# A change to a kernel

A Trainium2 kernel in raw Bass. Each change is traced through the code before it is run; then its result is given, and at the end why.

## The inputs

From the reference program:

~~~python
D_MODEL = 1024
BATCH = 1
SEQ = 512
DEPTH = 1
HEAD_DIM = 64
ROPE_THETA = 10000.0
Q_BLOCK = 128
A_HEADS = 8
A_WIDTH = A_HEADS * HEAD_DIM
A_KV_RANK = 128
A_IDX_HEADS = 4
A_IDX_DIM = 64
A_TOPK_MAX = 256
B_HEADS = 8
B_GROUPS = 2
B_REP = B_HEADS // B_GROUPS
B_WIDTH = B_HEADS * HEAD_DIM
B_KV_WIDTH = B_GROUPS * HEAD_DIM
B_CMP_STRIDE = 16
B_CMP_LEN = 2 * B_CMP_STRIDE
B_CMP_HIDDEN = 256
B_SLC_LEN = 64
B_SLC_TOP = 16
B_WINDOW = 512
D_FF = 2816
MIX_IN_WIDTH = (A_WIDTH + A_KV_RANK + A_IDX_HEADS * A_IDX_DIM + A_IDX_DIM + A_IDX_HEADS
                + B_WIDTH + 6 * B_KV_WIDTH + 3 * B_HEADS + 2 * D_MODEL)
N_MOD = 9
ALPHA = (2.0 * DEPTH) ** 0.25
BETA = (8.0 * DEPTH) ** -0.25
LN_EPS = 1e-5
NEG = -1e30
FORCE_BONUS = 1e4
kernel_name = "hybrid_dsa_nsa_macaron_deepnorm_adaln"
_drawn_inputs = setup_inputs
def setup_inputs(seed: int = 0) -> dict:
    key = jax.random.key(seed)
    ks = jax.random.split(key, 32)
    L = DEPTH
    def w(k, shape, fan_in, scale=1.0):
        return jax.random.normal(k, (L,) + shape, jnp.float32) * (scale * fan_in ** -0.5)
    def gain(k, n):
        return 1.0 + 0.02 * jax.random.normal(k, (L, n), jnp.float32)
    def bias(k, shape):
        return 0.02 * jax.random.normal(k, (L,) + shape, jnp.float32)
    D = D_MODEL
    return {
        "x": jax.random.normal(ks[0], (BATCH, SEQ, D), jnp.float32),
        "c": jax.random.normal(ks[1], (BATCH, D), jnp.float32),
        "w_ada": w(ks[2], (D, N_MOD * D), D),
        "b_ada": bias(ks[3], (N_MOD * D,)),
        "ffn1_w_in": w(ks[4], (D, 2 * D_FF), D),
        "ffn1_w_out": w(ks[5], (D_FF, D), D_FF, BETA),
        "ln1_g": gain(ks[6], D),
        "ln1_b": bias(ks[7], (D,)),
        "w_mix_in": w(ks[8], (D, MIX_IN_WIDTH), D),
        "kv_norm_g": gain(ks[9], A_KV_RANK),
        "w_kv_up": w(ks[10], (A_KV_RANK, 2 * HEAD_DIM), A_KV_RANK),
        "cmp_pe_k": 0.1 * jax.random.normal(ks[11], (L, B_CMP_LEN, HEAD_DIM), jnp.float32),
        "cmp_w1_k": w(ks[12], (B_CMP_LEN * HEAD_DIM, B_CMP_HIDDEN), B_CMP_LEN * HEAD_DIM),
        "cmp_w2_k": w(ks[13], (B_CMP_HIDDEN, HEAD_DIM), B_CMP_HIDDEN),
        "cmp_pe_v": 0.1 * jax.random.normal(ks[14], (L, B_CMP_LEN, HEAD_DIM), jnp.float32),
        "cmp_w1_v": w(ks[15], (B_CMP_LEN * HEAD_DIM, B_CMP_HIDDEN), B_CMP_LEN * HEAD_DIM),
        "cmp_w2_v": w(ks[16], (B_CMP_HIDDEN, HEAD_DIM), B_CMP_HIDDEN),
        "w_br_a": w(ks[17], (A_WIDTH, D), A_WIDTH),
        "w_br_b": w(ks[18], (B_WIDTH, D), B_WIDTH),
        "w_mix_out": w(ks[19], (D, D), D, BETA),
        "ln2_g": gain(ks[20], D),
        "ln2_b": bias(ks[21], (D,)),
        "ffn2_w_in": w(ks[22], (D, 2 * D_FF), D),
        "ffn2_w_out": w(ks[23], (D_FF, D), D_FF, BETA),
        "ln3_g": gain(ks[24], D),
        "ln3_b": bias(ks[25], (D,)),
    }
def setup_inputs(seed=0):
    import zlib
    import numpy as np
    out = dict(_drawn_inputs(seed))
    spreads = {}
    factors = {'b_ada': 4.503,
     'ln1_g': 2.684,
     'ln1_b': 2.769,
     'kv_norm_g': 8.0,
     'cmp_pe_k': 8.0,
     'cmp_w1_k': 3.404,
     'cmp_w2_k': 3.312,
     'cmp_pe_v': 8.0,
     'ln2_g': 7.89,
     'ln2_b': 7.405,
     'ln3_g': 8.082,
     'ln3_b': 8.003}
    for name, (base, spread) in spreads.items():
        noise = np.random.default_rng([zlib.crc32(name.encode()), seed]).standard_normal(out[name].shape)
        drawn = base * np.exp(spread * noise) if base else spread * noise
        out[name] = __import__('jax').numpy.asarray(drawn.astype(out[name].dtype))
    for name, factor in factors.items():
        out[name] = (out[name] * factor).astype(out[name].dtype)
    return out
~~~

## The kernel

This version passes the check below. Parts that the changes do not touch are left out, as marked.

~~~python
from contextlib import ExitStack
import concourse.bass as bass
from concourse import mybir
F32 = mybir.dt.float32
F32R = mybir.dt.float32r
BF16 = mybir.dt.bfloat16
ACT = mybir.ActivationFunctionType
ALU = mybir.AluOpType
AX = mybir.AxisListType.X
P = 128
S = 512
D = 1024
DC = D // P
FF = 2816
FC = FF // P
HD = 64
QB = S // P
NH = 8
HC = NH * HD // P
NI = 4
# ... lines 21 to 24 left out
TAKEN = -3e38
NMOD = 9
NADA = NMOD * DC
NC = 31
CW = 32
CL2 = 16
UW = DC * P
OUT_UNITS = 3
FFN_UNITS = 2 * FC + OUT_UNITS * DC
MIX0 = FFN_UNITS
N_ROPE = 12
N_MIX = 18
N_GATE = 2 * DC
BR0 = MIX0 + N_MIX + N_GATE
MO0 = BR0 + DC
FFN2 = MO0 + DC
UNITS = FFN2 + FFN_UNITS
RAW = 4
SPLIT = 2
CREDIT = 2
# ... lines 45 to 51 stand in the diff
C_ID, C_CAUSAL, C_CMP, C_VALID = 0, P, 2 * P, 2 * P + QB * CW
C_N = C_VALID + QB
M_W2K, M_W2V, M_WK, M_WV, M_PEK, M_PEV = 0, 256, 384, 512, 576, 608
M_N = 640
def batch(q):
    return max(1, S // (P * (q + 1)))
# ... lines 58 to 86 stand in the diff
            return stack.enter_context(nc.sbuf_tensor(name, shape, dt))
        def sem(name):
            return ctx.enter_context(nc.semaphore(name))
        xa = sb("xa", [P, DC, S])
        raw = [sb(f"raw{i}", [P, UW]) for i in range(RAW)]
        w_hi = [sb(f"w_hi{i}", [P, UW], F32R) for i in range(SPLIT)]
        w_lo = [sb(f"w_lo{i}", [P, UW], F32R) for i in range(SPLIT)]
        tmp = [sb(f"tmp{i}", [P, S]) for i in range(8)]
        vec = sb("vec", [P, V_N])
        con = sb("con", [P, C_N])
# ... lines 97 to 106 left out
        gb = sb("gb", [P, QB, 3 * NH])
        kcmp = sb("kcmp", [P, 2, CW])
        vbd = sb("vbd", [P, 2, 4 * HD])
        sums = sb("sums", [P, QB, 4, NH])
        fac = sb("fac", [P, 4, NH])
        nmax = sb("nmax", [P, 4, 4])
        nmax_c = sb("nmax_c", [P, NH])
        ub = [tmp[0], tmp[1], tmp[6], tmp[7]]
        max8 = sb("max8", [P, 3, 8])
        with ExitStack() as use_u:
            u_hi = sb("u_hi", [P, DC, S], F32R, use_u)
            u_lo = sb("u_lo", [P, DC, S], F32R, use_u)
# ... lines 119 to 125 stand in the diff
            ada_first = sb("ada_first", [P, ADA_FIRST, D], F32, use_start)
        with ExitStack() as use_ffn:
            h_hi = sb("h_hi", [P, FC, S], F32R, use_ffn)
            h_lo = sb("h_lo", [P, FC, S], F32R, use_ffn)
            ada = [sb(f"ada{i}", [P, D], F32, use_ffn) for i in range(ADA_RING)]
            c_act = sb("c_act", [P, D], F32, use_ffn)
# ... lines 132 to 141 stand in the diff
        sb("rest_of_masks", [P, 64])
        gates = sb("gates", [P, N_GATE, S])
        w1 = gates[:, :, :].rearrange("p a b -> p (a b)").rearrange("p (t l n) -> p t l n", t=2, l=CL2)
        with ExitStack() as early:
            ki2 = sb("ki2", [P, S], F32, early)
            small = sb("small", [P, S], F32, early)
            kvl = sb("kvl", [P, S], F32, early)
            kvsq = sb("kvsq", [P, S], F32, early)
            kc = sb("kc", [P, S], F32, early)
            vc = sb("vc", [P, S], F32, early)
            vs_t = sb("vs_t", [P, S], F32, early)
            vw_t = sb("vw_t", [P, S], F32, early)
            cmp_in = [sb(f"cmp_in{t}", [P, CL2, 2, NC], F32, early) for t in range(2)]
            hid_k = sb("hid_k", [P, 2, 2, CW], F32, early)
            hid_v = sb("hid_v", [P, 2, 2, 4, CW], F32, early)
            cs_tab = sb("cs_tab", [P, 2, S], F32, early)
            acc = [sb(f"acc{q}", [P, P * (q + 1)], F32, early) for q in range(1, QB)]
# ... lines 159 to 166 stand in the diff
        cmp_mask = con[:, C_CMP:C_VALID].rearrange("p (q c) -> p q c", q=QB)
        cos, sin = cs_tab[:, 0, :], cs_tab[:, 1, :]
        w2k = smw[:, M_W2K:M_W2V].rearrange("p (a b) -> p a b", a=2)
        w2v = smw[:, M_W2V:M_WK].rearrange("p (a b) -> p a b", a=2)
        pe_tab = [smw[:, o:o + 32].rearrange("p (a l) -> p a l", a=2) for o in (M_PEK, M_PEV)]
        c_loaded, vec_loaded, con_loaded = sem("c_loaded"), sem("vec_loaded"), sem("con_loaded")
        rope_loaded, w1_loaded = sem("rope_loaded"), sem("w1_loaded")
        raw_loaded = [sem(f"raw_loaded{i}") for i in range(RAW)]
        chunk_loaded = [sem(f"chunk_loaded{k}") for k in range(DC)]
        ada_loaded = [sem(f"ada_loaded{i}") for i in range(ADA_RING)]
        hi_ready, lo_ready = sem("hi_ready"), sem("lo_ready")
        units_done = sem("units_done")
        consts_ready = sem("consts_ready")
        c_ready, ada_done = sem("c_ready"), sem("ada_done")
        silu_done, hmul_done, hh_done, h_ready = sem("silu_done"), sem("hmul_done"), sem("hh_done"), sem("h_ready")
        z_done, sq_done, added_done = sem("z_done"), sem("sq_done"), sem("added_done")
        centred, t_ready = sem("centred"), sem("t_ready")
        sum_ready, stats_done = sem("sum_ready"), sem("stats_done")
        mean_ready, mean2_ready = sem("mean_ready"), sem("mean2_ready")
        var_ready, std_ready = sem("var_ready"), sem("std_ready")
        ub_ready, uh_ready, u_ready, xa_ready = sem("ub_ready"), sem("uh_ready"), sem("u_ready"), sem("xa_ready")
        mix_evac, rope_done = sem("mix_evac"), sem("rope_done")
        ms_done, kv_std, kvn_ready = sem("ms_done"), sem("kv_std"), sem("kvn_ready")
        small_turned, small_read = sem("small_turned"), sem("small_read")
        logits_done, relu_done, acc_done = sem("logits_done"), sem("relu_done"), sem("acc_done")
        kv_done, kv_read = sem("kv_done"), sem("kv_read")
        v_turned, v_read = sem("v_turned"), sem("v_read")
        cmp_in_ready, hid_done, hid_ready = sem("cmp_in_ready"), sem("hid_done"), sem("hid_ready")
# ... lines 195 to 202 stand in the diff
        final_ready, stored = sem("final_ready"), sem("stored")
        dve_step = sem("dve_step")
        key_pieces = [(0, k_a[:, :], slice(0, P), slice(0, P))]
        for g in range(2):
            for at in (0, HD):
                for n in range(2):
                    rows = slice(g * HD, (g + 1) * HD)
                    key_pieces.append((1 + 2 * n + g, roped[rows, 6 + n, :], rows, slice(at, at + HD)))
        def query_pieces(m, q):
            pieces = []
            for r in range(2):
                rows = slice(r * HD, (r + 1) * HD)
                src = roped[rows, (2, 8)[m]:(2, 8)[m] + 4, q * P:(q + 1) * P]
                heads = slice(r, NH, 2) if m == 0 else slice(r * 4, r * 4 + 4)
# ... lines 217 to 222 stand in the diff
            def load_unit(slot, u):
                src = stream[bass.ts(u, 1), :, :].rearrange("a p n -> (a p) n")
                sp.dma_start(raw[slot][:, :], src).then_inc(raw_loaded[slot], 16)
            def load_ada(slot, b):
                src = w_ada_t[bass.ts(b, 1), :, :].rearrange("a p n -> (a p) n")
                sp.dma_start(ada[slot][:, :], src).then_inc(ada_loaded[slot], 16)
            def units(first, count, with_ada=False):
                with sp.Fori(0, count // RAW) as it:
                    for k in range(RAW):
                        sp.wait_ge(lo_ready, it * RAW + (first + k - RAW + 1))
# ... lines 233 to 275 left out
        def _(pool):
# ... lines 277 to 294 left out
            for first in (2, 8):
                q = roped[:, first:first + 4, :]
                nc.gpsimd.tensor_scalar(q, q, HD ** -0.5, 0.0, ALU.mult, ALU.add).then_inc(q_scaled, 1)
            def queries_lo(m, q):
                for r, (src, hi, lo) in enumerate(query_pieces(m, q)):
                    pool.wait_ge(q_hi_done, 4 * q + 2 * m + r + 1)
                    nc.gpsimd.tensor_tensor(lo, src, hi.bitcast(F32), ALU.subtract).then_inc(q_ready, 1)
                    pool.wait_ge(q_ready, 4 * q + 2 * m + r + 1)
            pool.wait_ge(q_scaled, 2)
            for m in range(2):
                queries_lo(m, 0)
            for n, (j, src, rows, to) in enumerate(key_pieces):
                pool.wait_ge(k_hi_done, len(key_pieces))
# ... lines 308 to 316 stand in the diff
        def _(pe):
            def unit(u, slot, groups):
                pe.wait_ge(lo_ready, u + 1)
                at = 0
                for psum, x_hi, x_lo, chunks, first, last in groups:
                    for n, k in enumerate(chunks):
                        w = slice(at * P, (at + 1) * P)
                        one, end = first and n == 0, last and n == len(chunks) - 1
                        nc.tensor.matmul(psum, w_hi[slot][:, w], x_hi[:, k, :], start=one, stop=False)
                        nc.tensor.matmul(psum, w_hi[slot][:, w], x_lo[:, k, :], start=False, stop=False)
                        mm = nc.tensor.matmul(psum, w_lo[slot][:, w], x_hi[:, k, :], start=False, stop=end)
                        at += 1
                mm.then_inc(units_done, 1)
            def first_pair(u, psums, ready, count, x_hi=u_hi, x_lo=u_lo):
                pe.wait_ge(lo_ready, u + 2)
                for k in range(DC):
                    pe.wait_ge(ready, count + k + 1)
                    w = slice(k * P, (k + 1) * P)
                    for i, psum in enumerate(psums):
# ... lines 336 to 338 left out
                        mm = nc.tensor.matmul(psum, w_lo[slot][:, w], x_hi[:, k, :], start=False, stop=k == DC - 1)
# ... lines 340 to 381 left out
                    mm = nc.tensor.matmul(bank[6 + n][:, :], ones_d[:, :], of, start=part == "sums", stop=part != "sums")
# ... lines 383 to 420 left out
            for t in range(2):
                pe.wait_ge(cmp_in_ready, 4 * (t + 1))
                for hc in range(2):
                    for l in range(CL2):
                        mm = nc.tensor.matmul(bank[t][:, hc * 64:hc * 64 + 2 * NC], w1[:, t, l, hc * P:(hc + 1) * P],
# ... lines 426 to 430 left out
            for hc in range(2):
                mm = nc.tensor.matmul(bank[4][:, :2 * CW], w2k[:, hc, :],
# ... lines 433 to 435 left out
            for g in range(2):
                for hc in range(2):
                    mm = nc.tensor.matmul(bank[5][:, g * HD:(g + 1) * HD],
                                          hid_v[:, hc, g, :, :].rearrange("p r i -> p (r i)"), w2v[:, hc, :],
                                          start=hc == 0, stop=hc == 1)
            mm.then_inc(cmp_done, 1)
            pe.wait_ge(kv_read, 2)
            pe.wait_ge(v_cut, 1)
            with pe.Fori(0, N_GATE // 2) as it:
                for b in range(2):
                    pe.wait_ge(gate_done, it * 2 + (b + 1))
# ... lines 447 to 457 stand in the diff
                        mm = nc.tensor.matmul(heads[:, c, :, :], roped[:, 8 + c, q * P:(q + 1) * P],
                                              kcmp[:, :, :].rearrange("p g i -> p (g i)"), start=True, stop=True)
                    mm.then_inc(s_done, 1)
                    return
                if h == 0 and kind != "w":
                    pe.wait_ge(q_ready, 4 * q + 2 * (1 + (kind == "s")))
                for hh in range(h, h + batch(q)):
                    to = ps[:, (hh - h) * keys:(hh - h + 1) * keys]
                    j = 0 if kind == "a" else (1 if kind == "s" else 3) + hh // 4
                    query = q_cut[int(kind != "a")][:, hh, :]
                    nc.tensor.matmul(to, query, k_hi[:, j, :keys], start=True, stop=False)
                    nc.tensor.matmul(to, query, k_lo[:, j, :keys], start=False, stop=False)
                    if kind == "a" and q:
                        pe.wait_ge(mask_ready, q)
                        mm = nc.tensor.matmul(to, ident_b[:, :], mask_a[q - 1][:, :], start=False, stop=True)
                    else:
                        mm = nc.tensor.matmul(to[:, keys - P:], ident_b[:, :], causal_b[:, :], start=False, stop=True)
# ... lines 475 to 537 stand in the diff
                    unit(it * 2 + (BR0 + b), b,
                         [(bank[2 * b + m][:, :], y_hi[m], y_lo[m], range(HC), True, True) for m in range(2)])
            first_pair(MO0, (bank[4][:, :], bank[5][:, :]), m_ready, 0, m_hi, m_lo)
            with pe.Fori(0, DC // 2 - 1) as it:
                for b in range(2):
                    pe.wait_ge(z_done, it * 2 + (DC + b + 1 + CREDIT))
# ... lines 544 to 548 left out
        def _(act):
            def copy(to, of, scale=1.0):
                return nc.scalar.activation(to, of, ACT.Copy, scale=scale)
# ... lines 552 to 556 left out
            def unit_hi(u):
                if u < UNITS:
                    act.wait_ge(raw_loaded[u % RAW], 16 * (u // RAW + 1))
                    act.wait_ge(units_done, u + 1)
                    copy(w_hi[u % SPLIT][:, :], raw[u % RAW][:, :]).then_inc(hi_ready, 1)
# ... lines 562 to 654 left out
            turned = bank[3][:, :].rearrange("p (q f) -> p q f", q=QB)
            copy(wi[:, :, :], turned[:, :, HD:HD + NI], scale=NI ** -0.5).then_inc(small_read, 1)
            nc.scalar.activation(gb[:, :, :], turned[:, :, HD + NI:HD + NI + 3 * NH], ACT.Sigmoid).then_inc(small_read, 1)
# ... lines 658 to 663 left out
                    act.wait_ge(rope_done, N_ROPE + 3)
                nc.scalar.activation(tmp[n % 2][:, :P * (q + 1)], bank[4 + n % 2][:, :P * (q + 1)], ACT.Relu)\
                    .then_inc(relu_done, 1)
# ... lines 667 to 676 stand in the diff
                for hc in range(2):
                    hid = bank[t][:, hc * 64:hc * 64 + 2 * NC].rearrange("p (g i) -> p g i", g=2)
                    if t == 0:
# ... lines 680 to 686 left out
            for g in range(2):
                rows = slice(g * HD, (g + 1) * HD)
# ... lines 689 to 694 left out
            def queries_hi(m, q):
                for src, hi, _ in query_pieces(m, q):
                    copy(hi, src).then_inc(q_hi_done, 1)
            def keys_hi(pieces):
                for j, src, rows, to in pieces:
                    copy(k_hi[to, j, :], src).then_inc(k_hi_done, 1)
            beside = [lambda: keys_hi(key_pieces[1:5]), lambda: keys_hi(key_pieces[5:]),
                      lambda: queries_hi(0, 0), lambda: queries_hi(1, 0)]
            for b in range(4):
                unit_hi(MIX0 + N_MIX + b + 2)
                act.wait_ge(units_done, MIX0 + N_MIX + b + 1 + CREDIT)
                nc.scalar.activation(gates[:, b, :], bank[6 + b % 2][:, :], ACT.Sigmoid).then_inc(gate_done, 1)
                if b == 2:
                    act.wait_ge(q_scaled, 2)
                if b == 3:
# ... lines 710 to 762 stand in the diff
                copy(m_hi[:, c, :], tmp[c % 2][:, :]).then_inc(mh_done, 1)
            squares(DC, MO0, 1, lambda c: (aff[:, 2, c:c + 1], aff[:, 3, c:c + 1]))
            norm(1, FFN2 + 1)
# ... lines 766 to 768 left out
            for k in range(DC):
                act.wait_ge(t_ready, 3 * DC + k + 1)
                nc.scalar.activation(xa[:, k, :], xa[:, k, :], ACT.Identity, scale=vec[:, V_LN + 4 * DC + k:V_LN + 4 * DC + k + 1],
                                     bias=vec[:, V_LN + 5 * DC + k:V_LN + 5 * DC + k + 1]).then_inc(final_ready, 1)
        @block.vector
        def _(dve):
            count, turn = [0], [None]
            def mark(instruction):
                instruction.then_inc(dve_step, 1)
                count[0] += 1
            def hold():
                dve.wait_ge(dve_step, count[0] if turn[0] is None else turn[0][0] * turn[0][1] + count[0])
            def step(instruction):
                mark(instruction)
                hold()
            tt = nc.vector.tensor_tensor
# ... lines 785 to 789 left out
            def unit_lo(u):
                if u < UNITS:
                    lo_at(u, None, 0, 0)
# ... lines 793 to 926 left out
            for t, src in enumerate((kc, vc)):
# ... lines 928 to 932 left out
                for par in range(2):
                    for g in range(2):
                        rows = slice(g * HD, (g + 1) * HD)
                        x = src[rows, :].rearrange("p (i l a) -> p a l i", i=S // 16, l=8, a=2)
                        for half in range(2):
                            dst = cmp_in[t][par * HD:(par + 1) * HD, half * 8:(half + 1) * 8, g, :]
                            pe_v = pe_tab[t][rows, par, half * 8:(half + 1) * 8].unsqueeze(2).to_broadcast([HD, 8, NC])
                            add = tt(dst, x[:, par, :, half:half + NC], pe_v, ALU.add)
# ... lines 941 to 947 left out
            for n in range((QB - 1) * NI):
# ... lines 949 to 951 left out
                if h == 0:
                    nc.vector.tensor_scalar(a, r, wi[:, q, h:h + 1], None, ALU.mult).then_inc(acc_done, 1)
                else:
                    dve.wait_ge(acc_done, n)
                    nc.vector.scalar_tensor_tensor(out=a, in0=r, scalar=wi[:, q, h:h + 1], in1=a,
                                                   op0=ALU.mult, op1=ALU.add).then_inc(acc_done, 1)
            dve.wait_ge(acc_done, (QB - 1) * NI)
            for q in range(1, QB):
                last = acc[q - 1][:, q * P:]
                step(tt(last, last, causal, ALU.add))
# ... lines 962 to 1006 stand in the diff
                step(tt(cmp_s[:, :, :], ps[:, :NH * CW].rearrange("p (h c) -> p h c", h=NH), mask, ALU.add))
# ... lines 1008 to 1068 stand in the diff
                dve.wait_ge(units_done, CREDIT + BR0 + c + 1)
                tt(tmp[b][:, :], bank[2 * b][:, :], gates[:, c, :], ALU.mult)
                tt(tmp[2 + b][:, :], bank[2 * b + 1][:, :], gates[:, DC + c, :], ALU.mult).then_inc(merge_done, 1)
                dve.wait_ge(merge_done, CREDIT + c + 1)
                tt(tmp[b][:, :], tmp[b][:, :], tmp[2 + b][:, :], ALU.add).then_inc(mf_ready, 1)
                dve.wait_ge(mh_done, c + 1)
                tt(m_lo[:, c, :], tmp[b][:, :], m_hi[:, c, :].bitcast(F32), ALU.subtract).then_inc(m_ready, 1)
# ... lines 1076 to 1093 left out
        first = np.stack([a, b], 1).reshape(2 * FC, P, UW)
# ... lines 1095 to 1098 left out
    cut = np.cumsum([NH * HD, P, NI * HD, HD, NI, NH * HD, 6 * P, 3 * NH, 2 * D])
    qa, kv, qi, ki, wi, qb, kv6, gb, gm = np.split(w, cut[:-1], axis=1)
    small = np.concatenate([ki, wi, gb, np.zeros((D, P - HD - NI - 3 * NH), w.dtype)], 1)
    pairs = np.arange(NH).reshape(2, NH // 2).T.ravel()
# ... lines 1103 to 1160 left out
~~~

## The check

Each version is built for the chip and then run in the instruction-level simulator with its race detector on. The run must end, and the outputs must be finite and agree with the reference within bounds. A version can fail by a data race, a semaphore race, a deadlock, NaN or inf, wrong values, a read of memory that it has not written, or a refusal by the build. The simulator fills memory that was never written with NaN and refuses most reads of bytes that still belong to an earlier tile.

## Change 1, to the kernel above

~~~diff
--- before.py
+++ after.py
@@ -45,7 +45,7 @@
 ADA_FIRST = 2 * DC
 ADA_LATE = ADA_FIRST + 2 * FC
 ADA_RING = 2
-TURN_LAG = 4
+TURN_LAG, VALUE_LAG, SUM_LAG, CUT_LAG = 4, 5, 6, 7
 ADA_WITH = [[ADA_LATE + 2 * c, ADA_LATE + 2 * c + 1] if c < 4 else [ADA_LATE + 4 + c] for c in range(DC)]
 V_BADA, V_LN, V_KVG = 0, NADA, NADA + 6 * DC
 V_N = V_KVG + 1
@@ -58,29 +58,27 @@
 def schedule():
     items = []
     for q in range(QB):
-        a = [("a", q, h) for h in range(0, NH, batch(q))]
-        b = [(kind, q, h) for kind in "sw" for h in range(0, NH, batch(q))] + [("c", q, 0)]
-        if q:
-            a.insert(TURN_LAG, ("yb", q - 1, 0))
-        b.insert(TURN_LAG, ("ya", q, 0))
-        items += a + b
-    return items + [("-", 0, 0)] * TURN_LAG + [("yb", QB - 1, 0)]
+        items += [("a", q, h) for h in range(0, NH, batch(q))]
+        items.append(("c", q, 0))
+        for g in range(2):
+            items += [(kind, q, h) for kind in "sw" for h in range(4 * g, 4 * g + 4, batch(q))]
+    return items
 def decoder_layer(nc, x_t, c_row, w_ada_t, vecs, consts, rope_tab, small_w, cmp_w1, stream, out):
     items = schedule()
     n_items = len(items)
-    turned = [i for i, it in enumerate(items) if it[0] != "-"]
-    turn_no = {i: t for t, i in enumerate(turned)}
-    scored = [i for i, it in enumerate(items) if it[0] in "aswc"]
-    score_no = {i: n for n, i in enumerate(scored)}
-    group_no = {}
-    for kind, q, _ in items:
-        if kind in "aswc":
-            group_no.setdefault((kind, q), len(group_no))
-    cut = [i for i in turned if items[i][0] != "c"]
-    cut_no = {i: t for t, i in enumerate(cut)}
-    last_a = {q: max(i for i in scored if items[i][:2] == ("a", q)) for q in range(QB)}
-    last_w = {q: max(i for i in scored if items[i][:2] == ("w", q)) for q in range(QB)}
-    group_end = {group_no[items[i][0], items[i][1]]: n for n, i in enumerate(scored)}
+    pairs = []
+    for i, (kind, q, h) in enumerate(items):
+        if kind == "c":
+            continue
+        if batch(q) == 1 and h % 2:
+            pairs[-1][1].append(i)
+        else:
+            pairs.append((4 * q + 2 * (kind != "a") + h // 4, [i]))
+    pair_of = {i: (u, part) for u, (_, its) in enumerate(pairs) for part, i in enumerate(its)}
+    cut_no = {i: n for n, i in enumerate(pair_of)}
+    result_end = {r: its[-1] for r, its in pairs}
+    last_a = {q: max(i for i, it in enumerate(items) if it[:2] == ("a", q)) for q in range(QB)}
+    last_b = {q: max(i for i, it in enumerate(items) if it[:2] == ("w", q)) for q in range(QB)}
     ctx = ExitStack()
     with ctx:
         def sb(name, shape, dt=F32, stack=ctx):
@@ -119,7 +117,9 @@
         y_hi = [sb(f"y_hi{m}", [P, HC, S], F32R) for m in range(2)]
         y_lo = [sb(f"y_lo{m}", [P, HC, S], F32R) for m in range(2)]
         k_a = tmp[4]
-        probs, (o_a, o_b, o_tmp) = tmp[0:3], tmp[3:6]
+        probs = [tmp[i] for i in (0, 1, 2, 5, 7)]
+        y_part, y_sum = tmp[3], tmp[4]
+        probs_t_hi, probs_t_lo = w_hi, w_lo
         cmp_s = tmp[6][:, :NH * CW].rearrange("p (h c) -> p h c", h=NH)
         cmp_t = tmp[6][:, NH * CW:]
         with ExitStack() as use_start:
@@ -132,10 +132,10 @@
         with ExitStack() as mixers:
             with ExitStack() as use_rope:
                 roped = sb("roped", [P, N_ROPE, S], F32, use_rope)
-            v_s = [sb(f"v_s_{part}", [P, QB, P], F32R, mixers) for part in ("hi", "lo")]
+            v_s = sb("v_s", [P, QB * 2, 2, HD], F32R, mixers)
             sb("rest_of_roped", [P, (N_ROPE - 2) * S], F32, mixers)
-            v_a = [sb(f"v_a_{part}", [P, QB, HD], F32R, mixers) for part in ("hi", "lo")]
-            v_w = [sb(f"v_w_{part}", [P, QB, P], F32R, mixers) for part in ("hi", "lo")]
+            v_a = sb("v_a", [P, QB, 2, HD], F32R, mixers)
+            v_w = sb("v_w", [P, QB * 2, 2, HD], F32R, mixers)
             mask_a = [sb(f"mask_a{q}", [P, P * (q + 1)], BF16, mixers) for q in range(1, QB)]
         m_hi = sb("m_hi", [P, DC, S], F32R)
         m_lo = sb("m_lo", [P, DC, S], F32R)
@@ -159,8 +159,6 @@
         k_hi = sb("k_hi", [P, 5, S], F32R)
         k_lo = sb("k_lo", [P, 5, S], F32R)
         q_cut = [sb(f"q_cut{m}", [P, NH, P], F32R) for m in range(2)]
-        probs_t_hi = [sb(f"probs_t_hi{i}", [P, S], F32R) for i in range(2)]
-        probs_t_lo = [sb(f"probs_t_lo{i}", [P, S], F32R) for i in range(2)]
         bank = [ctx.enter_context(nc.psum_tensor(f"bank{i}", [P, S], F32)) for i in range(8)]
         ident = con[:, C_ID:C_ID + P]
         causal = con[:, C_CAUSAL:C_CAUSAL + P]
@@ -195,8 +193,10 @@
         cmp_done, cmp_read = sem("cmp_done"), sem("cmp_read")
         gate_done, q_scaled, mask_ready = sem("gate_done"), sem("q_scaled"), sem("mask_ready")
         s_done, max_done, exp_done = sem("s_done"), sem("max_done"), sem("exp_done")
-        t_done, pv_done, group_read = sem("t_done"), sem("pv_done"), sem("group_read")
-        t_hi_done, t_read, ob_ready = sem("t_hi_done"), sem("t_read"), sem("ob_ready")
+        fac_ready, scaled = sem("fac_ready"), sem("scaled")
+        t_done, t_hi_done, t_read, pv_done = sem("t_done"), sem("t_hi_done"), sem("t_read"), sem("pv_done")
+        y_part_ready, y_summed = sem("y_part_ready"), sem("y_summed")
+        y_hi_done, y_ready = sem("y_hi_done"), sem("y_ready")
         k_hi_done, k_ready = sem("k_hi_done"), sem("k_ready")
         v_cut, q_hi_done, q_ready = sem("v_cut"), sem("q_hi_done"), sem("q_ready")
         merge_done, mf_ready, mh_done, m_ready = sem("merge_done"), sem("mf_ready"), sem("mh_done"), sem("m_ready")
@@ -217,6 +217,13 @@
                 other = slice((1 - r) * HD, (2 - r) * HD)
                 pieces.append((src, q_cut[m][rows, heads, :], q_cut[m][other, heads, :]))
             return pieces
+        def pair_heads(tile, q, t):
+            heads = max(2, batch(q))
+            apart = S if batch(q) == 1 else P * (q + 1)
+            return tile[:, :heads * apart].rearrange("p (h k) -> p h k", h=heads)[:, :, t * P:(t + 1) * P]
+        def y_cut(tile, r):
+            q, x = r // 4, r % 2
+            return tile[r % 4 // 2][:, 2 * x:2 * x + 2, q * P:(q + 1) * P]
         block = ctx.enter_context(nc.Block())
         @block.sync
         def _(sp):
@@ -308,9 +315,16 @@
                 nc.gpsimd.tensor_tensor(k_lo[to, j, :], src, k_hi[rows, j, :].bitcast(F32), ALU.subtract)\
                     .then_inc(k_ready, 1)
                 pool.wait_ge(k_ready, n + 1)
-            for q in range(1, QB):
-                for m in range(2):
-                    queries_lo(m, q)
+            for i, (kind, q, h) in enumerate(items):
+                heads = NH if kind == "c" else batch(q)
+                width = CW if kind == "c" else P * (q + 1)
+                p = probs[i % 5][:, :heads * width].rearrange("p (h k) -> p h k", h=heads)
+                pool.wait_ge(fac_ready, i + 1)
+                nc.gpsimd.tensor_tensor(p, p, fac[:, i % 4, :heads].unsqueeze(2).to_broadcast([P, heads, width]),
+                                        ALU.mult).then_inc(scaled, 1)
+                if q + 1 < QB and i in (last_a[q], last_b[q]):
+                    pool.wait_ge(scaled, i + 1)
+                    queries_lo(int(i == last_b[q]), q + 1)
             centre(1)
             centre(2)
         @block.tensor
@@ -447,11 +461,10 @@
                     unit(it * 2 + (MIX0 + N_MIX + b), b, [(bank[6 + b][:, :], u_hi, u_lo, range(DC), True, True)])
             def scores(i):
                 kind, q, h = items[i]
-                n = score_no[i]
                 keys = P * (q + 1)
-                if n >= 3:
-                    pe.wait_ge(exp_done, n - 2)
-                ps = bank[n % 3]
+                if i >= 3:
+                    pe.wait_ge(exp_done, i - 2)
+                ps = bank[i % 3]
                 if kind == "c":
                     heads = ps[:, :NH * CW].rearrange("p (g c i) -> p c g i", g=2, c=NH // 2)
                     for c in range(NH // 2):
@@ -475,63 +488,47 @@
                 mm.then_inc(s_done, 1)
             def turns(i):
                 kind, q, h = items[i]
-                if kind == "-":
-                    return
-                t = turn_no[i]
-                if t >= 2:
-                    pe.wait_ge(t_read, t - 1)
-                ps = bank[3 + t % 2]
-                if kind == "ya":
-                    src, width = o_a, HC
-                    pe.wait_ge(group_read, group_no["a", q] + 1)
-                elif kind == "yb":
-                    src, width = o_b, HC
-                    pe.wait_ge(ob_ready, q + 1)
-                else:
-                    src = probs[score_no[i] % 3]
-                    pe.wait_ge(exp_done, score_no[i] + 1)
-                    width = 2 if kind == "c" else batch(q) * (q + 1)
-                for t in range(width):
-                    tr = nc.tensor.transpose(ps[:, t * P:(t + 1) * P], src[:, t * P:(t + 1) * P], ident)
+                if i >= 2:
+                    pe.wait_ge(t_read, i - 1)
+                pe.wait_ge(scaled, i + 1)
+                for t in range(2 if kind == "c" else batch(q) * (q + 1)):
+                    tr = nc.tensor.transpose(bank[3 + i % 2][:, t * P:(t + 1) * P], probs[i % 5][:, t * P:(t + 1) * P], ident)
                 tr.then_inc(t_done, 1)
-            def values(i):
-                kind, q, h = items[i]
-                if kind not in "aswc":
-                    return
-                n, g = score_no[i], group_no[kind, q]
-                pe.wait_ge(t_read, turn_no[i] + 1)
-                if g >= 3 and h == 0:
-                    pe.wait_ge(group_read, g - 2)
-                ps = bank[5 + g % 3]
-                if kind == "c":
-                    for gg in range(2):
-                        mm = nc.tensor.matmul(ps[:, gg * 4 * HD:(gg + 1) * 4 * HD], cmp_t[:, gg * P:(gg + 1) * P],
-                                              vbd[:, gg, :], start=True, stop=True)
-                else:
-                    hi, lo = probs_t_hi[n % 2], probs_t_lo[n % 2]
-                    v_hi, v_lo = {"a": v_a, "s": v_s, "w": v_w}[kind]
-                    for hh in range(h, h + batch(q)):
-                        to = ps[:, hh * HD:(hh + 1) * HD]
-                        col = slice(0, HD) if kind == "a" else slice(hh // 4 * HD, (hh // 4 + 1) * HD)
-                        for t in range(q + 1):
-                            at = (hh - h) * (q + 1) + t
-                            pt = slice(at * P, (at + 1) * P)
-                            nc.tensor.matmul(to, hi[:, pt], v_hi[:, t, col], start=t == 0, stop=False)
-                            nc.tensor.matmul(to, hi[:, pt], v_lo[:, t, col], start=False, stop=False)
-                            mm = nc.tensor.matmul(to, lo[:, pt], v_hi[:, t, col], start=False, stop=t == q)
+            def values(u):
+                r, its = pairs[u]
+                kind, q, h = items[its[0]]
+                pe.wait_ge(t_read, its[-1] + 1)
+                first, last = u == 0 or pairs[u - 1][0] != r, its[-1] == result_end[r]
+                if first and r >= 3:
+                    pe.wait_ge(y_summed, r - 2)
+                ps = bank[5 + r % 3]
+                heads = max(2, batch(q))
+                to = ps[:, h % 4 * P:(h % 4 + heads) * P].rearrange("p (h k) -> p h k", h=heads)
+                for t in range(q + 1):
+                    v = v_a[:, t, :, :] if kind == "a" else (v_s if kind == "s" else v_w)[:, 2 * t + h // 4, :, :]
+                    v = v.rearrange("p a d -> p (a d)")
+                    for n, part in enumerate((probs_t_hi, probs_t_lo)):
+                        mm = nc.tensor.matmul(to, v, pair_heads(part[u % 2], q, t), start=first and t == 0 and n == 0,
+                                              stop=t == q and n == 1)
+                if kind == "w" and last:
+                    g = h // 4
+                    for x in range(4):
+                        mm = nc.tensor.matmul(ps[:HD, x * P:(x + 1) * P], vbd[:, g, x * HD:(x + 1) * HD],
+                                              cmp_t[:, g * P:(g + 1) * P], start=False, stop=True)
                 mm.then_inc(pv_done, 1)
             pe.wait_ge(k_ready, len(key_pieces))
             pe.wait_ge(v_cut, 3)
             pe.wait_ge(cmp_read, 10)
             pe.wait_ge(gate_done, CREDIT + N_GATE)
-            for i in range(n_items + 3):
-                if i < n_items and items[i][0] in "aswc":
+            for i in range(n_items + VALUE_LAG):
+                if i < n_items:
                     scores(i)
-                if 0 <= i - 2 < n_items:
-                    turns(i - 2)
-                if 0 <= i - 3 < n_items:
-                    values(i - 3)
-            pe.wait_ge(t_read, len(turned))
+                if 0 <= i - TURN_LAG < n_items:
+                    turns(i - TURN_LAG)
+                j = i - VALUE_LAG
+                if j in pair_of and pairs[pair_of[j][0]][1][-1] == j:
+                    values(pair_of[j][0])
+            pe.wait_ge(y_ready, 4 * QB)
             with pe.Fori(0, DC // 2) as it:
                 for b in range(2):
                     pe.wait_ge(merge_done, it * 2 + (b + 1))
@@ -667,10 +664,10 @@
             act.wait_ge(kv_done, 2)
             copy(tmp[6][:, :], bank[6][:, :])
             swap(tmp[7], bank[6], P).then_inc(kv_read, 1)
-            copy(v_a[0][:, :, :], bank[7][:, :QB * HD].rearrange("p (t d) -> p t d", t=QB)).then_inc(kv_read, 1)
+            copy(v_a[:, :, 0, :], bank[7][:, :QB * HD].rearrange("p (t d) -> p t d", t=QB)).then_inc(kv_read, 1)
             act.wait_ge(v_turned, 2)
             for n, to in enumerate((v_s, v_w)):
-                copy(to[0][:, :, :], bank[2 + n][:, :].rearrange("p (t d) -> p t d", t=QB)).then_inc(v_read, 1)
+                copy(to[:, :, 0, :], bank[2 + n][:, :].rearrange("p (t d) -> p t d", t=2 * QB)).then_inc(v_read, 1)
             act.wait_ge(consts_ready, 10)
             for t in range(2):
                 act.wait_ge(hid_done, t + 1)
@@ -710,53 +707,65 @@
                     act.wait_ge(rope_done, N_ROPE + 4)
                     keys_hi(key_pieces[:1])
                 beside[b]()
-            with act.Fori(0, N_GATE // 4 - 1) as it:
+            with act.Fori(0, N_GATE // 4 - 2) as it:
                 for b in range(4):
                     hi_at(MIX0 + N_MIX + 4, it, 4, b + 2)
                     act.wait_ge(units_done, it * 4 + (MIX0 + N_MIX + b + 5 + CREDIT))
                     act.wait_ge(consts_ready, 1)
                     nc.scalar.activation(gates[:, bass.ts(it * 4 + (b + 4), 1), :], bank[6 + b % 2][:, :].unsqueeze(1),
                                          ACT.Sigmoid).then_inc(gate_done, 1)
+            for b in range(N_GATE - 4, N_GATE):
+                if MIX0 + N_MIX + b + 2 < BR0:
+                    unit_hi(MIX0 + N_MIX + b + 2)
+                act.wait_ge(units_done, MIX0 + N_MIX + b + 1 + CREDIT)
+                nc.scalar.activation(gates[:, b, :], bank[6 + b % 2][:, :], ACT.Sigmoid).then_inc(gate_done, 1)
             def exps(i):
                 kind, q, h = items[i]
-                n = score_no[i]
-                act.wait_ge(max_done, n + 1)
-                if n >= 3:
-                    act.wait_ge(t_done, turn_no[scored[n - 3]] + 1)
+                act.wait_ge(max_done, i + 1)
+                if i >= 5:
+                    act.wait_ge(t_done, i - 4)
                 if kind == "c":
-                    nc.scalar.activation(probs[n % 3][:, :NH * CW], tmp[6][:, :NH * CW],
-                                         ACT.Exp).then_inc(exp_done, 1)
+                    nc.scalar.activation(probs[i % 5][:, :NH * CW], tmp[6][:, :NH * CW], ACT.Exp).then_inc(exp_done, 1)
                 else:
                     keys = P * (q + 1)
                     for b in range(batch(q)):
                         col = slice(b * keys, (b + 1) * keys)
-                        last = nc.scalar.activation(probs[n % 3][:, col], bank[n % 3][:, col], ACT.Exp,
-                                                    bias=nmax[:, n % 4, b:b + 1],
+                        last = nc.scalar.activation(probs[i % 5][:, col], bank[i % 3][:, col], ACT.Exp,
+                                                    bias=nmax[:, i % 4, b:b + 1],
                                                     accum_out=sums[:, q, "aswc".index(kind), h + b:h + b + 1])
                     last.then_inc(exp_done, 1)
-                if q + 1 < QB and i in (last_a[q], last_w[q]):
-                    queries_hi(int(kind == "w"), q + 1)
-            def reads(i):
-                kind, q, h = items[i]
-                if kind in "-c":
+                if q + 1 < QB and i in (last_a[q], last_b[q]):
+                    queries_hi(int(i == last_b[q]), q + 1)
+            def turned_hi(i):
+                if items[i][0] == "c":
                     return
-                ps = bank[3 + turn_no[i] % 2]
-                act.wait_ge(t_done, turn_no[i] + 1)
-                if kind in ("ya", "yb"):
-                    m = int(kind == "yb")
-                    copy(y_hi[m][:, :, q * P:(q + 1) * P], ps[:, :].rearrange("p (t c) -> p t c", t=HC))\
-                        .then_inc(t_hi_done, 1)
-                else:
-                    n = score_no[i]
-                    if n >= 2:
-                        act.wait_ge(pv_done, n - 1)
-                    width = batch(q) * (q + 1) * P
-                    copy(probs_t_hi[n % 2][:, :width], ps[:, :width]).then_inc(t_hi_done, 1)
-            for i in range(n_items + 2):
-                if i < n_items and items[i][0] in "aswc":
+                u, part = pair_of[i]
+                q = items[i][1]
+                act.wait_ge(t_done, i + 1)
+                if u >= 2:
+                    act.wait_ge(pv_done, u - 1)
+                width = batch(q) * (q + 1) * P
+                copy(probs_t_hi[u % 2][:, part * S:part * S + width], bank[3 + i % 2][:, :width]).then_inc(t_hi_done, 1)
+            results = {i: r for r, i in result_end.items()}
+            for i in range(n_items + CUT_LAG - 1):
+                if i < n_items:
                     exps(i)
-                if 0 <= i - 2 < n_items:
-                    reads(i - 2)
+                if 0 <= i - TURN_LAG < n_items:
+                    turned_hi(i - TURN_LAG)
+                if i - SUM_LAG in results:
+                    r = results[i - SUM_LAG]
+                    act.wait_ge(pv_done, pair_of[i - SUM_LAG][0] + 1)
+                    if r:
+                        act.wait_ge(y_summed, r)
+                    copy(y_part[:HD, :], bank[5 + r % 3][HD:, :]).then_inc(y_part_ready, 1)
+                if i - CUT_LAG in results:
+                    r = results[i - CUT_LAG]
+                    act.wait_ge(y_summed, r + 1)
+                    copy(y_cut(y_hi, r), y_sum[:, :2 * P].rearrange("p (c k) -> p c k", c=2)).then_inc(y_hi_done, 1)
+            unit_hi(BR0)
+            act.wait_ge(y_summed, 4 * QB)
+            copy(y_cut(y_hi, 4 * QB - 1), y_sum[:, :2 * P].rearrange("p (c k) -> p c k", c=2)).then_inc(y_hi_done, 1)
+            unit_hi(BR0 + 1)
             for c in range(DC):
                 unit_hi(BR0 + c + 2)
                 act.wait_ge(mf_ready, c + 1)
@@ -962,45 +971,52 @@
             dve.wait_ge(kv_read, 1)
             rotate(k_a[:, :], tmp[6], tmp[7], P, None, tmp[5])
             dve.wait_ge(kv_read, 2)
-            tt(v_a[1][:, :, :], bank[7][:, :QB * HD].rearrange("p (t d) -> p t d", t=QB), v_a[0][:, :, :].bitcast(F32),
+            tt(v_a[:, :, 1, :], bank[7][:, :QB * HD].rearrange("p (t d) -> p t d", t=QB), v_a[:, :, 0, :].bitcast(F32),
                ALU.subtract).then_inc(v_cut, 1)
             for n, v in enumerate((v_s, v_w)):
                 dve.wait_ge(v_read, n + 1)
-                tt(v[1][:, :, :], bank[2 + n][:, :].rearrange("p (t d) -> p t d", t=QB), v[0][:, :, :].bitcast(F32),
+                tt(v[:, :, 1, :], bank[2 + n][:, :].rearrange("p (t d) -> p t d", t=2 * QB), v[:, :, 0, :].bitcast(F32),
                    ALU.subtract).then_inc(v_cut, 1)
-            with dve.Fori(0, N_GATE // 4) as it:
+            def top_round(u, done, with_unit=True):
+                def lo(x):
+                    if with_unit:
+                        cols = slice(x * UW // 2, (x + 1) * UW // 2)
+                        return tt(w_lo[u % SPLIT][:, cols], raw[u % RAW][:, cols], w_hi[u % SPLIT][:, cols].bitcast(F32),
+                                  ALU.subtract)
+                hold()
+                if with_unit:
+                    dve.wait_ge(hi_ready, done)
+                lo(0)
+                for q in range(3):
+                    last = nc.vector.max(max8[:, q, :], acc[q][:, :])
+                mark(last)
+                hold()
+                if with_unit:
+                    lo(1).then_inc(lo_ready, 1)
+                for q in range(3):
+                    last = nc.vector.match_replace(acc[q][:, :], max8[:, q, :], acc[q][:, :], TAKEN)
+                mark(last)
+            with dve.Fori(0, N_GATE // 4 - 1) as it:
                 turn[0] = (it, 2 * 4)
                 for b in range(4):
                     u = MIX0 + N_MIX + b + 2
-                    lo = [lambda cols=slice(x * UW // 2, (x + 1) * UW // 2): tt(
-                        w_lo[u % SPLIT][:, cols], raw[u % RAW][:, cols], w_hi[u % SPLIT][:, cols].bitcast(F32),
-                        ALU.subtract) for x in range(2)]
-                    hold()
-                    dve.wait_ge(hi_ready, it * 4 + (u + 1))
-                    lo[0]()
-                    for q in range(3):
-                        last = nc.vector.max(max8[:, q, :], acc[q][:, :])
-                    mark(last)
-                    hold()
-                    lo[1]().then_inc(lo_ready, 1)
-                    for q in range(3):
-                        last = nc.vector.match_replace(acc[q][:, :], max8[:, q, :], acc[q][:, :], TAKEN)
-                    mark(last)
-                turn[0], count[0] = None, count[0] + 2 * 4 * (N_GATE // 4 - 1)
+                    top_round(u, it * 4 + (u + 1))
+                turn[0], count[0] = None, count[0] + 2 * 4 * (N_GATE // 4 - 2)
+            for u in range(BR0 - 2, BR0 + 2):
+                top_round(u, u + 1, with_unit=u < BR0)
             hold()
             for q in range(3):
                 nc.vector.tensor_scalar(mask_a[q][:, :], acc[q][:, :], TAKEN / 2, NEG, ALU.is_gt, ALU.mult)\
                     .then_inc(mask_ready, 1)
             def maxima(i):
                 kind, q, h = items[i]
-                n = score_no[i]
-                dve.wait_ge(s_done, n + 1)
-                ps = bank[n % 3]
+                dve.wait_ge(s_done, i + 1)
+                ps = bank[i % 3]
                 if kind != "c":
-                    if n >= 4:
-                        dve.wait_ge(exp_done, n - 3)
+                    if i >= 4:
+                        dve.wait_ge(exp_done, i - 3)
                     heads = ps[:, :batch(q) * P * (q + 1)].rearrange("p (b k) -> p b k", b=batch(q))
-                    nc.vector.tensor_reduce(nmax[:, n % 4, :batch(q)], heads, AX, ALU.max, negate=True)\
+                    nc.vector.tensor_reduce(nmax[:, i % 4, :batch(q)], heads, AX, ALU.max, negate=True)\
                         .then_inc(max_done, 1)
                     return
                 mask = cmp_mask[:, q, :].unsqueeze(1).to_broadcast([P, NH, CW])
@@ -1008,61 +1024,68 @@
                 step(nc.vector.tensor_reduce(nmax_c[:, :], cmp_s[:, :, :], AX, ALU.max, negate=True))
                 tt(cmp_s[:, :, :], cmp_s[:, :, :], nmax_c[:, :].unsqueeze(2).to_broadcast([P, NH, CW]), ALU.add)\
                     .then_inc(max_done, 1)
-            def reads(i):
+            def factors(i):
                 kind, q, h = items[i]
-                if kind == "-":
+                heads = NH if kind == "c" else batch(q)
+                total = sums[:, q, "aswc".index(kind), h:h + heads]
+                f = fac[:, i % 4, :heads]
+                dve.wait_ge(exp_done, i + 1)
+                if i >= 4:
+                    dve.wait_ge(scaled, i - 3)
+                if kind == "c":
+                    p = probs[i % 5][:, :NH * CW].rearrange("p (h c) -> p h c", h=NH)
+                    step(nc.vector.tensor_reduce(total, p, AX, ALU.add))
+                if kind == "a":
+                    nc.vector.reciprocal(f, total).then_inc(fac_ready, 1)
                     return
-                ps = bank[3 + turn_no[i] % 2]
+                step(nc.vector.reciprocal(f, total))
+                at = NH * "csw".index(kind) + h
+                gate = tt(f, f, gb[:, q, at:at + heads], ALU.mult)
                 if kind == "c":
-                    n = score_no[i]
-                    dve.wait_ge(exp_done, n + 1)
-                    p = probs[n % 3][:, :NH * CW].rearrange("p (h c) -> p h c", h=NH)
-                    step(nc.vector.tensor_reduce(sums[:, q, 3, :], p, AX, ALU.add))
-                    dve.wait_ge(t_done, turn_no[i] + 1)
+                    step(gate)
+                    gate = nc.vector.tensor_scalar(f, f, con[:, C_VALID + q:C_VALID + q + 1], None, ALU.mult)
+                gate.then_inc(fac_ready, 1)
+            def turned_lo(i):
+                kind, q, h = items[i]
+                ps = bank[3 + i % 2]
+                if kind == "c":
+                    dve.wait_ge(t_done, i + 1)
                     nc.vector.tensor_copy(cmp_t, ps[:, :2 * P]).then_inc(t_read, 1)
                     return
+                u, part = pair_of[i]
+                col = slice(part * S, part * S + batch(q) * (q + 1) * P)
                 dve.wait_ge(t_hi_done, cut_no[i] + 1)
-                if kind in ("ya", "yb"):
-                    m = int(kind == "yb")
-                    tt(y_lo[m][:, :, q * P:(q + 1) * P], ps[:, :].rearrange("p (t c) -> p t c", t=HC),
-                       y_hi[m][:, :, q * P:(q + 1) * P].bitcast(F32), ALU.subtract).then_inc(t_read, 1)
-                else:
-                    b, width = score_no[i] % 2, batch(q) * (q + 1) * P
-                    tt(probs_t_lo[b][:, :width], ps[:, :width], probs_t_hi[b][:, :width].bitcast(F32),
-                       ALU.subtract).then_inc(t_read, 1)
-            def finish(g, kind, q):
-                n = "aswc".index(kind)
-                dve.wait_ge(pv_done, group_end[g] + 1)
-                step(nc.vector.reciprocal(fac[:, n, :], sums[:, q, n, :]))
-                if kind != "a":
-                    gate = {"c": 0, "s": NH, "w": 2 * NH}[kind]
-                    step(tt(fac[:, n, :], fac[:, n, :], gb[:, q, gate:gate + NH], ALU.mult))
-                if kind == "c":
-                    step(nc.vector.tensor_scalar(fac[:, n, :], fac[:, n, :],
-                                                       con[:, C_VALID + q:C_VALID + q + 1], None, ALU.mult))
-                if kind in "as" and q:
-                    before = items.index(("ya" if kind == "a" else "yb", q - 1, 0))
-                    dve.wait_ge(t_done, turn_no[before] + 1)
-                f = fac[:, n, :].unsqueeze(2).to_broadcast([P, NH, HD])
-                ps = bank[5 + g % 3][:, :].rearrange("p (h d) -> p h d", h=NH)
-                to = {"a": o_a, "s": o_b}.get(kind, o_tmp)
-                tt(to[:, :].rearrange("p (h d) -> p h d", h=NH), ps, f, ALU.mult).then_inc(group_read, 1)
-                dve.wait_ge(group_read, g + 1)
-                if kind == "w":
-                    step(tt(o_b[:, :], o_b[:, :], o_tmp[:, :], ALU.add))
-                if kind == "c":
-                    tt(o_b[:, :], o_b[:, :], o_tmp[:, :], ALU.add).then_inc(ob_ready, 1)
-            ends = {}
-            for g, n in group_end.items():
-                ends.setdefault(scored[n] + 4, []).append(g)
-            names = {g: kq for kq, g in group_no.items()}
-            for i in range(n_items + 6):
-                if i < n_items and items[i][0] in "aswc":
+                tt(probs_t_lo[u % 2][:, col], ps[:, :col.stop - col.start], probs_t_hi[u % 2][:, col].bitcast(F32),
+                   ALU.subtract).then_inc(t_read, 1)
+            def sum_up(r):
+                dve.wait_ge(y_part_ready, r + 1)
+                if r:
+                    dve.wait_ge(y_ready, r)
+                for odd in range(2):
+                    rows = slice(odd * HD, (odd + 1) * HD)
+                    a, b = [x[:HD, :].rearrange("p (c o k) -> p c o k", c=2, o=2)[:, :, odd, :]
+                            for x in (bank[5 + r % 3], y_part)]
+                    add = tt(y_sum[rows, :2 * P].rearrange("p (c k) -> p c k", c=2), a, b, ALU.add)
+                add.then_inc(y_summed, 1)
+            def cut(r):
+                dve.wait_ge(y_hi_done, r + 1)
+                tt(y_cut(y_lo, r), y_sum[:, :2 * P].rearrange("p (c k) -> p c k", c=2), y_cut(y_hi, r).bitcast(F32),
+                   ALU.subtract).then_inc(y_ready, 1)
+            results = {i: r for r, i in result_end.items()}
+            for i in range(n_items + CUT_LAG - 1):
+                if i < n_items:
                     maxima(i)
-                if 0 <= i - 2 < n_items:
-                    reads(i - 2)
-                for g in ends.get(i, []):
-                    finish(g, *names[g])
+                if 0 <= i - 1 < n_items:
+                    factors(i - 1)
+                if 0 <= i - TURN_LAG < n_items:
+                    turned_lo(i - TURN_LAG)
+                if i - SUM_LAG in results:
+                    sum_up(results[i - SUM_LAG])
+                if i - CUT_LAG in results:
+                    cut(results[i - CUT_LAG])
+            unit_lo(BR0)
+            cut(4 * QB - 1)
+            unit_lo(BR0 + 1)
             for c in range(DC):
                 unit_lo(BR0 + c + 2)
                 b = c % 2
~~~

### Trace

1. The hunks, in order.
- Constants: TURN_LAG 4, VALUE_LAG 5, SUM_LAG 6, CUT_LAG 7.
- `schedule()`: per q the order is a, c, then per group s and w. `pairs`, `pair_of`, `cut_no`, `result_end` replace the old maps.
- Buffers: `probs` becomes tmp 0,1,2,5,7; `y_part`, `y_sum` are tmp 3 and 4; `probs_t_hi/lo` become `w_hi/w_lo`.
- `v_s`, `v_a`, `v_w` become single tiles with hi and lo side by side; four `probs_t` tiles go.
- Semaphores: `fac_ready`, `scaled`, `y_part_ready`, `y_summed`, `y_hi_done`, `y_ready` are new; `group_read` and `ob_ready` go.
- `pair_heads` and `y_cut` are new views.
- Pool scales probs in place, then runs `queries_lo`.
- PE: scores in banks 0-2, turns in banks 3-4, transposed values in banks 5-7, final wait on `y_ready`.
- ACT: V copies, gate loop split, `exps`, `turned_hi`, `y_part` copy, `y_hi` copy, late `unit_hi(BR0)`.
- DVE: V cuts, `top_round`, `factors`, `turned_lo`, `sum_up`, `cut`, late `unit_lo(BR0)`.

2. Schedule by hand. batch(q) = 4, 2, 1, 1. For q=0: item 0 = (a,0,0), 1 = (a,0,4), 2 = c, 3 = s0, 4 = w0, 5 = s4, 6 = w4. For q=1: a at 7-10, c at 11, and s/w from 12 to 19. q=2 and q=3 have 25 items each, so n_items = 70. Pairs number 6+12+12+12 = 42. Results r = 4q + 2·(kind != "a") + h//4: item 0 gives r=0, item 1 gives r=1, items 3,4 give r=2, items 5,6 give r=3. `result_end` starts {0:0, 1:1, 2:4, 3:6}.

3. V tiles. v_s was 2·4·128 = 1024 words and is now 8·2·64 = 1024; v_a stays 512. The aliasing over `roped` therefore keeps its offsets. `bank[2+n]` split with t=8 gives block 2t+g, and `v_s[:, 2*t + h//4]` reads the same block. This closes.

4. Can `w_hi` be overwritten while gate weights are live? BR0 = 68+18+16 = 102. Conversions are units 2-5 static, 6-13 in two Fori trips, then 14 and 15 under `if MIX0 + N_MIX + b + 2 < BR0`. Before `exps`, ACT waits `units_done` at BR0+2, which covers the last gate unit (CREDIT is 2). At the end ACT waits `pv_done` 42 before `unit_hi(BR0)`, and `sum_up(15)` stands before `unit_lo(BR0)` on DVE. No overlap.

5. `top_round` counts. The Fori runs 3 trips of 8 marks; the body counts 8 and `2 * 4 * (N_GATE // 4 - 2)` adds 16, giving 24. Four static rounds follow, so there are 16 rounds as before, with lo for units 2-15. Each `hold()` separates max from match_replace. This is consistent.

6. Ring reuse. `exps(i)` waits `t_done` i-4, so item i-5 has left its probs slot. `factors(i)` waits `scaled` i-3, so item i-4 has left its fac slot. `maxima` waits `exp_done` i-3 for nmax. Transposes wait `t_read` i-1 for banks 3/4. Pool waits `fac_ready` i+1, which follows `exp_done`; PE waits `scaled` i+1. Each is exact.

7. Accumulation in banks 5-7. `start=first and t == 0 and n == 0` fires once per result. The Trainium skill's PSUM page states that the first flagged matmul clears bits over the whole bank in the written quadrants, and later unflagged ones overwrite where clear and add where set. Later head columns overwrite, w adds onto s, and the compressed term adds into rows 0-63, all in issue order on PE. On the chip `stop` has no effect there. The arithmetic is right.

8. `cmp_t`: written by `turned_lo` of c, read at the last w of each group. For q=1 the write waits `t_done` of item 11, whose transposes are issued in PE trip 15, after values of item 6 in trip 11; the PSUM page says matmuls complete in program order. Closed by `dve.wait_ge(t_done, i + 1)`.

9. Query tiles. ACT rewrites q_cut[0] after `exps(last_a[q])`, which waits for its scores through max_done; Pool then waits q_hi_done 4q+2m+r+1 for the new q. PE trip 7 needs q_ready 6, produced after item 1; trip 12 needs q_ready 8, produced after item 6. No cycle there.

10. `sum_up` operands: one PSUM input and `y_part`, both from partition 0, output at 0 or 64. Only one tensor comes from PSUM, and no pair of SBUF inputs exists. `y_part` is rewritten only after `y_summed` r. PE reuses a result bank after `y_summed` r-2, which covers result r-3.

11. Does `y_sum` reuse work in DVE program order? `sum_up(r)` holds `if r: dve.wait_ge(y_ready, r)`. The only increment of `y_ready` is in `cut`: `.then_inc(y_ready, 1)`, itself on DVE. The name is new in this diff, so the unchanged unseen lines cannot credit it. In the DVE loop the test `if i - SUM_LAG in results: sum_up(...)` stands above `if i - CUT_LAG in results: cut(...)`. When two results end on adjacent items, both fire in one trip, sum first.

12. Trips by hand on DVE:
- i=5: maxima(5), factors(4), turned_lo(1); no result.
- i=6: `sum_up(0)`: y_part_ready 1, no y_ready wait; y_summed = 1. `cut`: item -1 is absent.
- i=7: maxima(7), factors(6), turned_lo(3), then 7-6 = 1 is in results: `sum_up(1)` waits y_part_ready 2 and y_ready 1. `cut(0)` belongs to 7-7 = 0, the next line of the same trip.

13. Can y_part_ready reach 2? ACT trip 7 waits pv_done 2 (PE trip 6) and y_summed 1, both met, and copies. ACT then waits y_summed 1 and copies y_hi for r=0, so y_hi_done = 1. Everything `cut(0)` needs is present, but DVE stands at y_ready ≥ 1 with y_ready = 0 and cannot reach it. PE stops soon after, for want of `exp_done` and `t_read`.

14. Could another adjacency matter, or could the tail save it? Items 4 and 6 are two apart, so `cut(2)` in trip 11 would precede `sum_up(3)` in trip 12. Only the q=0 a pair is adjacent, and it suffices. The tail's late `cut(15)` is sound but never reached.

15. Weighing. No race, bad operand or unwritten read turned up before DVE trip 7. The self-wait between `sum_up(1)` and `cut(0)` depends on no timing: it is met on every schedule. The forecast is a deadlock on the vector queue.

Verdict before the run: it deadlocks (chance of passing: 3 in 100).

### Result

The version deadlocked.

~~~text
DeadlockException: Deadlock detected!
simulate(): machine quiescent with 44 timeline(s) still parked — deadlock:
  core 0 I-1636: parked on SemWait { wait: SyncWait { sync_type: semaphore, id: 173, ant_name: Some("t_read"), wait_mode: sem_ge_imm, wait_value: Some(5), wait_reg: None }, receive_overhead_ns: 29 }
  core 0 I-3995: parked on SemWait { wait: SyncWait { sync_type: semaphore, id: 167, ant_name: Some("max_done"), wait_mode: sem_ge_imm, wait_value: Some(9), wait_reg: None }, receive_overhead_ns: 4 }
  core 0 I-420: parked on SemWait { wait: SyncWait { sync_type: semaphore, id: 169, ant_name: Some("fac_ready"), wait_mode: sem_ge_imm, wait_value: Some(8), wait_reg: None }, receive_overhead_ns: 35 }
~~~

## Why change 1 failed

Another version passed the same check. Against the failing version (the hunks that bear on the fault; one other is left out):

~~~diff
--- before.py
+++ after.py
@@ -45,7 +45,7 @@
 ADA_FIRST = 2 * DC
 ADA_LATE = ADA_FIRST + 2 * FC
 ADA_RING = 2
-TURN_LAG, VALUE_LAG, SUM_LAG, CUT_LAG = 4, 5, 6, 7
+TURN_LAG, VALUE_LAG, SUM_LAG, CUT_LAG = 4, 6, 7, 8
 ADA_WITH = [[ADA_LATE + 2 * c, ADA_LATE + 2 * c + 1] if c < 4 else [ADA_LATE + 4 + c] for c in range(DC)]
 V_BADA, V_LN, V_KVG = 0, NADA, NADA + 6 * DC
 V_N = V_KVG + 1
@@ -748,20 +747,20 @@
                 copy(probs_t_hi[u % 2][:, part * S:part * S + width], bank[3 + i % 2][:, :width]).then_inc(t_hi_done, 1)
             results = {i: r for r, i in result_end.items()}
             for i in range(n_items + CUT_LAG - 1):
+                if 0 <= i - TURN_LAG < n_items:
+                    turned_hi(i - TURN_LAG)
                 if i < n_items:
                     exps(i)
-                if 0 <= i - TURN_LAG < n_items:
-                    turned_hi(i - TURN_LAG)
+                if i - CUT_LAG in results:
+                    r = results[i - CUT_LAG]
+                    act.wait_ge(y_summed, r + 1)
+                    copy(y_cut(y_hi, r), y_sum[:, :2 * P].rearrange("p (c k) -> p c k", c=2)).then_inc(y_hi_done, 1)
                 if i - SUM_LAG in results:
                     r = results[i - SUM_LAG]
                     act.wait_ge(pv_done, pair_of[i - SUM_LAG][0] + 1)
                     if r:
                         act.wait_ge(y_summed, r)
                     copy(y_part[:HD, :], bank[5 + r % 3][HD:, :]).then_inc(y_part_ready, 1)
-                if i - CUT_LAG in results:
-                    r = results[i - CUT_LAG]
-                    act.wait_ge(y_summed, r + 1)
-                    copy(y_cut(y_hi, r), y_sum[:, :2 * P].rearrange("p (c k) -> p c k", c=2)).then_inc(y_hi_done, 1)
             unit_hi(BR0)
             act.wait_ge(y_summed, 4 * QB)
             copy(y_cut(y_hi, 4 * QB - 1), y_sum[:, :2 * P].rearrange("p (c k) -> p c k", c=2)).then_inc(y_hi_done, 1)
@@ -1079,10 +1078,10 @@
                     factors(i - 1)
                 if 0 <= i - TURN_LAG < n_items:
                     turned_lo(i - TURN_LAG)
+                if i - CUT_LAG in results:
+                    cut(results[i - CUT_LAG])
                 if i - SUM_LAG in results:
                     sum_up(results[i - SUM_LAG])
-                if i - CUT_LAG in results:
-                    cut(results[i - CUT_LAG])
             unit_lo(BR0)
             cut(4 * QB - 1)
             unit_lo(BR0 + 1)
~~~

`sum_up(1)` waits for an increment that stands later on its own queue. The only increment of `y_ready` is in `cut`, on DVE, yet `sum_up` holds `dve.wait_ge(y_ready, r)`. The loop tests `if i - SUM_LAG in results` before `if i - CUT_LAG in results`. `result_end` holds items 0 and 1 for results 0 and 1, so trip 7 meets 7-6 = 1 and 7-7 = 0: `sum_up(1)` needs `y_ready` 1 before `cut(0)` can give it.

The three printed waits do not name DVE, but their counts fit a stop there. After `maxima(7)`, `factors(6)` and `turned_lo(3)`, `max_done` is 8, `fac_ready` 7 and `t_read` 4. ACT wants 9 in `exps(8)`, Pool wants 8 for item 7, and PE wants 5 in `values` of item 4 in trip 9.

Putting `cut` above `sum_up` on DVE cures it. The lags become 7 and 8, so both still fall in one trip (8). The wait stays and is now met. ACT's matching order keeps the two queues in step; no run shows it to be needed. The rule comes from the code: a wait cannot be met by a later instruction of its own queue. The Trainium skill's page on DVE scalar operands and state calls the DVE queue one in-order queue, so a chip would hang too.

The trace in hindsight. The forecast was right. Steps 11 to 13 decided it: the self-wait on `y_ready`, with trip 7 as the first meeting. Recounting gives 70 items, 42 pairs, BR0 = 102, and results 0 and 1 as the only ones ending on adjacent items, as stated.

Step 13 is false in "for want of `exp_done` and `t_read`": in trip 9 `scores(9)` needs `exp_done` 7 and 8 is reached, so only `t_read` 5 stops PE. The message confirms that count.

Step 11 reasoned about left-out lines, soundly, from the new name. Step 7's remark on `stop` is settled for the chip by the PSUM page; the failing version's repeated `stop` in one bank is not run to its end. No second fault was named.

To carry over. When a software-pipelined loop gets two lagged stages on one engine and one waits for the other's increment, find the first trip in which both fire and check that the incrementing stage for the earlier result is issued first.
